# Two-layer adaptive-modulation network with feed-forward, attention and mLSTM blocks

A Trainium2 kernel in Tile, and a series of changes to it. Each change is traced through the code, then its result is given.

The kernel keeps 256 latent and 256 context tokens feature-major in SBUF and passes them through two layers of feed-forward, attention and mLSTM parts, each modulated by vectors computed from `c` and `c_ctx`. The operands of the large products are split into a high and a low float32r tile, and `mm3`, or a function such as `start`, `token_product` or `products` itself, multiplies the pairs on the PE into PSUM tiles of tags "mm" and "ps", eight banks in all. Weights arrive by DMA through the `RAW` tiles and are split into the seven `WB` slots of tag "w", while `start` overlaps the first modulation dots, on PE and DVE, with the first weight products. Side work such as the next normalisation and the later modulation dots is threaded in by `steps` and `side`. The tile framework's dependencies order reads and writes, and `pin` keeps chosen instructions in program order.

## The inputs

The reference program's inputs, by name, type and shape:

~~~text
x: float32 [1, 256, 1024]
c: float32 [1, 1024]
ctx: float32 [1, 256, 1024]
c_ctx: float32 [1024]
ada_w: float32 [2, 1024, 9216]
ada_b: float32 [2, 9216]
ln_g: float32 [2, 3, 1024]
ln_b: float32 [2, 3, 1024]
ffn_w_in: float32 [2, 2, 1024, 5632]
ffn_w_out: float32 [2, 2, 2816, 1024]
att_w_in: float32 [1, 1024, 1536]
att_q_gain: float32 [1, 128]
att_k_gain: float32 [1, 128]
att_w_out: float32 [1, 1024, 1024]
ml_w_in: float32 [1, 1024, 3088]
ml_gate_b: float32 [1, 16]
ml_conv_w: float32 [1, 3, 1024]
ml_conv_b: float32 [1, 1024]
ml_norm_g: float32 [1, 1024]
ml_w_out: float32 [1, 1024, 1024]
~~~

## The kernel

This version passes the check below. Parts that the changes do not touch are left out, as marked.

~~~python
import math
from contextlib import ExitStack
import numpy as np
import concourse.bass as bass
import concourse.tile as tile
from concourse import mybir
F32 = mybir.dt.float32
F32R = mybir.dt.float32r
BF16 = mybir.dt.bfloat16
I32 = mybir.dt.int32
AF = mybir.ActivationFunctionType
ALU = mybir.AluOpType
AX = mybir.AxisListType
PSUM = bass.MemoryType.PSUM
P = 128
D = 1024
ND = D // P
T = 512
TL = 256
LAT = (0, 256)
CTX = (256, 512)
BOTH = (0, 512)
NF = 22
NFH = 11
ALPHA = (2.0 * 2) ** 0.25
LINE = 16
BLOCK = 64
SH = 16
SHM = 48
LN_EPS = 1e-5
RMS_EPS = 1e-6
HEADS = 8
MH = 4
QK_SCALE = 128.0 ** -0.5
BIG = 1.0e30
RAW = 3
WB = 7
NSTART = 4
PEDOT = {0: (0, 1), 1: (0, 1), 2: (1,), 3: (1,), 5: (1,)}
WARM = 5
EIGHTH = (2, 4)
FILLED = {6: (0, 1, 2), 7: (3, 4, 5)}
LEAD = 4
TAIL = 4
ATTU = 4
HELD = 2
OUTAT = {18: (0,), 19: (1,), 21: (2,), 23: (3,), 25: (4,), 26: (5,)}
AHEAD = 3
S1B = 5
SQPE = ()
SQA = (7,)
APD = (4, 5, 6, 7)
APA = (0, 1, 2, 3, 4, 5, 6, 7)
QB = 2
SCALE = ('gpsimd', 'vector', 'vector')
FINE = 4
FINE0 = 1
FINEATT = 6
RAWU = 3
MLU = 3
OAT = (2, 3, 4, 5, 6, 7, 7, 8)
RAWSTEP = {(0, 7): 'v', (1, 4): 'r'}
RAWX = 1
FAFTER = 2
LAG = 2
TURNAT = {3: 0, 5: 1, 9: 1, 12: 0}
QAHEAD = 1
SUMSAT = 4
FLIP = 56
BESIDE = {1: (), 2: (2, 3)}
PIECES = 4
DOTS = {
# ... lines 73 to 76 left out
TAILSTEP = {(0, 3, 1): 'bmccccccc', (1, 0, 2): 'c', (1, 0, 6): 'v', (1, 1, 9): 'rxxxxxxxx'}
MTAILSTEP = {(0, 7, 0): 'bmccccccc', (1, 0, 3): 'c', (1, 1, 0): 'v', (1, 6, 0): 'r', (1, 7, 0): 'xxxxxxxx'}
LASTROW = 9
LASTK = 6
MLASTSTEP = {(0, 7, 3): 'bmccccccc'}
LEADSTEP = {
# ... lines 83 to 85 left out
ATTSTEP = {(1, 1): 'mcccccccc', (3, 6): 'v', (5, 0): 'rxxxxxxxx'}
MLSTEP = {(1, 0): 'mcccccccc', (3, 4): 'v', (3, 7): 'rxxxxxxxx'}
MIXAT = 20
MLLEAD = 7
FILL = (-1, -1, 1, 7)
POOLD = (2, 3, 4, 5)
POOLA = (0, 1, 2, 3, 4, 5, 6)
MAGIC = float(0x5F3759DF - (1 << 22))
V_ADAB = 0
V_LNG = 144
V_LNB = 192
V_CONVW = 240
V_CONVB = 264
V_NORMG = 272
V_GATEB = 280
V_GAIN = 284
V_N = 320
C_ID = 0
C_MASK = 128
C_ROPE = C_MASK + 2 * TL
C_N = C_ROPE + 4 * P
def part_k(part, k):
    return k // 4 * 8 + part * 4 + k % 4
class Stream:
    def __init__(self, b, chunks, sh=0):
        self.b, self.chunks, self.kept = b, chunks, (None, None)
        self.sh = sh if callable(sh) else lambda c: sh
    def __call__(self, i, w=P):
        c, o = divmod(i * P, 1024)
        if self.kept[0] != c:
            self.kept = (c, self.b.chunk(self.chunks[c], self.sh(c)))
        h, l = self.kept[1]
        return h[:, o : o + w], l[:, o : o + w]
class Keep(Stream):
    def __init__(self, b, chunks, sh=0, seen=None):
        super().__init__(b, chunks, sh)
        self.all = dict([seen.kept]) if seen else {}
    def __call__(self, i, w=P):
        c, o = divmod(i * P, 1024)
        if c not in self.all:
            self.all[c] = self.b.chunk(self.chunks[c], self.sh(c))
        h, l = self.all[c]
        return h[:, o : o + w], l[:, o : o + w]
class Body:
    def __init__(self, ctx, tc, a, out):
        self.tc, self.nc, self.a, self.out = tc, tc.nc, a, out
        self.n = 0
        self.sp = ctx.enter_context(tc.tile_pool(name="sp", bufs=1))
        self.pp = ctx.enter_context(tc.tile_pool(name="pp", bufs=1, space=PSUM))
# ... lines 135 to 138 left out
    def t(self, shape, dt=F32, tag=None, bufs=None, pool=None):
        self.n += 1
        kw = {"bufs": bufs} if bufs else {}
        return (pool or self.sp).tile(list(shape), dt, name=f"t{self.n}", tag=tag or f"u{self.n}", **kw)
    def tmp(self, w=512):
        return self.t([P, 512], tag="tmp", bufs=6)[:, :w]
    def small(self, w=16):
        return self.t([P, 16], tag="small", bufs=18)[:, :w]
    def mm(self):
        return self.t([P, 512], tag="mm", bufs=6, pool=self.pp)
    def ps(self):
        return self.t([P, 512], tag="ps", bufs=2, pool=self.pp)
# ... lines 151 to 158 left out
    def pair(self, dt=F32R, sh=0, n=1024):
        w = self.t([P, 2 * 1024 + BLOCK], dt, tag="w", bufs=WB)
        return [w[:, i * 1024 + sh : i * 1024 + sh + n] for i in range(2)]
    def chunk(self, src, sh=0):
        r = self.raw(src)
        h, l = self.pair(sh=sh)
        self.split(r, h, l)
        return h, l
    def split(self, x, h, l):
        self.behind(self.nc.scalar.copy(h, x))
        n = 1 if x.shape[-1] != 1024 else FINE if self.fine else FINE0
        for i in range(n):
            c = slice(i * 1024 // n, (i + 1) * 1024 // n)
            xs, hs, ls = (x, h, l) if n == 1 else (x[:, c], h[:, c], l[:, c])
            self.behind(self.nc.vector.tensor_tensor(out=ls, in0=xs, in1=hs.bitcast(F32), op=ALU.subtract))
    def behind(self, ins):
        last = self.fence.get(ins.ins.engine)
        if last is not None:
            edge = mybir.DependencyInfo(mybir.DependencyClass.NoSync, mybir.DependencyReason.DATA)
            self.tc.add_manual_dep(ins.ins, last.ins.name, edge, reason="behind the start")
    def mm3(self, out, w, x, first, last, pin=False, group=True):
        (wh, wl), (xh, xl) = w, x
        mm = lambda *k, **kw: self.nc.tensor.matmul(*k, skip_group_check=not group, **kw)
# ... lines 182 to 186 left out
    def x(self, d, g):
        return self.xh[:, d, g[0] : g[1]], self.xl[:, d, g[0] : g[1]]
    def rsqrt(self, v, w, eps, scale=1.0):
        x = self.small(w)
        self.nc.vector.tensor_scalar(x, v, 0.5 * scale, 0.5 * eps, ALU.mult, ALU.add)
        return self.rsqrt_half(x, w)
    def rsqrt_half(self, x, w, pin=lambda ins: ins):
        V = self.nc.vector
# ... lines 195 to 219 left out
    def silu_c(self):
        pool = ExitStack()
        self.n += 1
        p = pool.enter_context(self.tc.tile_pool(name=f"cp{self.n}", bufs=1, side="right"))
        self.cp = p
        self.cb = self.t([P, 2, D], pool=p)
        return pool
    def silu_load(self, pin=lambda ins: ins):
        for v in range(2):
            pin(self.nc.sync.dma_start(self.cb[:, v, :], self.a["c2"][v : v + 1, :].broadcast_to([P, D])))
    def silu_all(self):
        pool = self.silu_c()
        self.silu_load()
        self.silu()
        return pool
    def silu(self, pin=lambda ins: ins):
        for v in range(2):
            pin(self.nc.scalar.activation(self.cb[:, v, :], self.cb[:, v, :], AF.Silu))
# ... lines 238 to 248 left out
    def setup_last(self):
        self.pin(self.nc.sync.dma_start(self.vec, self.a["vec"]))
        self.pin(self.nc.sync.dma_start(self.ident, self.a["const"][:, C_ID : C_ID + P]))
    def ada_load(self, layer, dt):
        if (layer, dt // ND) not in self.mod:
            self.mod[layer, dt // ND] = self.t([P, 2, ND])
        r = self.t([P, 1024], tag="ada", bufs=PIECES, pool=self.cp)
        self.nc.sync.dma_start(r, self.a["ada_w"][layer, dt])
        return r
# ... lines 258 to 265 left out
    def ada(self, layer, dt, vecs=(0, 1)):
        r = self.ada_load(layer, dt)
        for v in vecs:
            self.ada_dot(r, layer, dt, v)
    def flush(self):
        while self.waiting:
            r, layer, dt, vecs = self.waiting.pop(0)
            for v in vecs:
                self.ada_dot(r, layer, dt, v)
    def modv(self):
        return self.t([P, 2, ND], tag="modv", bufs=12)
    def mod_part(self, layer, ch, vs, ds):
        c = V_ADAB + layer * 72 + ch * 8
        n = vs.stop - vs.start
        return self.mod[layer, ch][:, vs, ds], self.vec[:, None, c + ds.start : c + ds.stop].broadcast_to([P, n, ds.stop - ds.start])
    def shift_(self, layer, ch, vs=slice(0, 2), ds=slice(0, ND), o=None):
        o = self.modv() if o is None else o
        m, b = self.mod_part(layer, ch, vs, ds)
        self.nc.vector.tensor_tensor(out=o[:, vs, ds], in0=m, in1=b, op=ALU.add)
        return o
    def scale1(self, layer, ch, vs=slice(0, 2), ds=slice(0, ND), o=None):
        o = self.modv() if o is None else o
        m, b = self.mod_part(layer, ch, vs, ds)
        self.nc.vector.scalar_tensor_tensor(o[:, vs, ds], m, 1.0, b, ALU.add, ALU.add)
        return o
    def half_gate(self, layer, ch, n=2):
        o = self.shift_(layer, ch, slice(0, n))
        self.nc.vector.tensor_scalar(o[:, :n], o[:, :n], 0.5, None, ALU.mult)
        return o
    def ln_cols(self, layer, i):
        c = layer * 24 + i * 8
        return self.vec[:, V_LNG + c : V_LNG + c + 8], self.vec[:, V_LNB + c : V_LNB + c + 8]
    def ln_mod(self, layer, i, mod, n=2):
        V = self.nc.vector
# ... lines 300 to 321 left out
    def pin(self, ins):
        return self.tc.keep_in_program_order(ins)
    def advance(self, i):
        if next(self.running[i], self) is self:
            self.running.pop(i)
    def steps(self, text):
        for c in text:
            if c in "bB":
                self.running.append(self.begin(LAT if c == "b" else CTX))
            else:
                self.advance(len(self.running) - 1 if c.isupper() else 0)
# ... lines 333 to 433 left out
    def modulate(self, z, d, g, c, e, eng):
        t0, t1 = g
        x = self.tmp(t1 - t0)
        xh = self.xh[:, d, t0:t1]
        self.nc.scalar.activation(xh, z, AF.Identity, bias=e, scale=c)
        self.nc.scalar.activation(x, z, AF.Identity, bias=e, scale=c)
        eng.tensor_tensor(out=self.xl[:, d, t0:t1], in0=x, in1=xh.bitcast(F32), op=ALU.subtract)
    def residual(self, n, pin=lambda ins: ins):
        for _ in range(min(n, len(self.later))):
            z, a, b, r = self.later.pop(0)
            if b is None:
                self.nc.scalar.activation(z, z, AF.Copy, scale=a)
            else:
                pin(self.nc.vector.scalar_tensor_tensor(z, z, a, r, ALU.mult, ALU.mult))
                self.nc.scalar.activation(z, z, AF.Identity, bias=b)
    def ffn_g(self, j, pa, pu, g, raw=False):
# ... lines 450 to 471 left out
        self.split(sl, gh[:, t0:t1], gl[:, t0:t1])
    def fast_operands(self, st):
        n = ND // 2 * TL
        x = self.t([P, 6 * n], F32R, pool=st)
        self.t([P, FLIP], pool=st)
        self.made = [[x[:, (2 * i + p) * n : (2 * i + p + 1) * n].rearrange("p (k f) -> p k f", f=TL) for p in range(2)] for i in range(3)]
    def fast_sums(self, i):
        V = self.nc.vector
        lo, up = slice(2 * i, 2 * i + 2), slice(ND // 2 + 2 * i, ND // 2 + 2 * i + 2)
        made = lambda k: [x[:, lo, :] for x in self.made[k]]
        def at(ks, g):
            return self.xh[:, ks, g[0] : g[1]], self.xl[:, ks, g[0] : g[1]]
        def whole(ks, g):
            o = self.tmp().rearrange("p (k f) -> p k f", k=2)
            h, l = at(ks, g)
            V.tensor_tensor(out=o, in0=h.bitcast(F32), in1=l.bitcast(F32), op=ALU.add)
            return o
        a, b = whole(lo, LAT), whole(lo, CTX)
        V.tensor_tensor(out=a, in0=a, in1=b, op=ALU.subtract)
        self.split(a, *at(lo, CTX))
        c = whole(up, CTX)
        V.tensor_tensor(out=b, in0=c, in1=b, op=ALU.subtract)
        self.split(b, *made(1))
        V.scalar_tensor_tensor(a, a, -1.0, c, ALU.mult, ALU.subtract)
        self.split(a, *made(0))
        d = whole(up, LAT)
        V.scalar_tensor_tensor(d, a, -1.0, d, ALU.mult, ALU.subtract)
        self.split(d, *made(2))
    def fast_in(self, j, w_in, st):
        nc, V, S = self.nc, self.nc.vector, self.nc.scalar
        half = 4 * P
        t4 = self.made[2]
        if j == NFH:
            w = self.t([P, 2 * 1024 + BLOCK], F32R, tag="w", bufs=WB)
            t4 = [w[:, FLIP + i * 1024 : FLIP + (i + 1) * 1024].rearrange("p (k f) -> p k f", f=TL) for i in range(2)]
            for i in range(2):
                S.copy(t4[i], self.made[2][i].bitcast(F32))
        r0, r1 = (self.raw(w_in[2 * j + i]) for i in range(2))
        sums = self.t([P, 4 * half], tag="sums", bufs=1, pool=st)
        part = lambda x, i: x[:, i * half : (i + 1) * half]
        a11, a21, a12, a22 = part(r0, 0), part(r0, 1), part(r1, 0), part(r1, 1)
        s1, s2, s4, s3 = (part(sums, i) for i in range(4))
        add = lambda o, x, y: V.tensor_tensor(out=o, in0=x, in1=y, op=ALU.add)
        ws = [self.pair(sh=SH, n=half)] + [self.pair(sh=SH) for _ in range(3)]
        self.split(a11, *ws[0])
        self.split(r1, *ws[1])
        add(s1, a21, a22)
        add(s2, s1, a11)
        add(s4, s2, a12)
        add(s3, a11, a21)
        self.split(sums[:, : 2 * half], *ws[2])
        self.split(sums[:, 2 * half :], *ws[3])
        w = {n: [part(x, i) for x in ws[p]] for n, p, i in (
            ("a11", 0, 0), ("a12", 1, 0), ("a22", 1, 1), ("s1", 2, 0), ("s2", 2, 1), ("s4", 3, 0), ("s3", 3, 1),
        )}
        of = lambda k0, g: lambda k: self.x(k0 + k, g)
        made = lambda i: lambda k: [x[:, k, :] for x in self.made[i]]
        def product(o, name, x, first, last):
            for k in range(ND // 2):
                c = slice(k * P, (k + 1) * P)
                self.mm3(o, [y[:, c] for y in w[name]], x(k), first and k == 0, last and k == ND // 2 - 1, group=False)
        x, yv, z = self.mm()[:, :TL], self.mm(), self.mm()[:, :TL]
        y, v = yv[:, :TL], yv[:, TL:]
        a, u = self.tmp(), self.tmp()
        product(x, "a11", of(0, LAT), True, False)
        S.copy(a[:, :TL], x)
        product(y, "a12", of(ND // 2, LAT), True, True)
        product(v, "s1", of(0, CTX), True, False)
        S.copy(u[:, TL:], v)
        product(x, "s2", made(0), False, False)
        S.copy(a[:, TL:], x)
        product(z, "a22", lambda k: [x[:, k, :] for x in t4], True, True)
        S.copy(u[:, :TL], z)
        product(v, "s4", of(ND // 2, CTX), False, True)
        V.tensor_tensor(out=a, in0=a, in1=yv, op=ALU.add)
        S.activation(a, a, AF.Silu)
        product(x, "s3", made(1), False, True)
        u2 = u.rearrange("p (n f) -> p n f", n=2)
        V.scalar_tensor_tensor(u2, x[:, None, :].broadcast_to([P, 2, TL]), -1.0, u2, ALU.mult, ALU.subtract)
        V.tensor_tensor(out=a, in0=a, in1=u, op=ALU.mult)
        gh, gl = self.gt[j] = tuple(self.t([P, self.gw], F32R, tag=k, bufs=self.gn, pool=self.gp) for k in ("gh", "gl"))
        self.split(a, gh, gl)
    def ffn(self, layer, s, gate, groups, side, start=None, cpool=None):
        nc, V = self.nc, self.nc.vector
        li = layer * 2 + s
        allg = BOTH
        call = lambda *k: side.get(k, lambda: None)()
        with self.tc.tile_pool(name=f"ffn{li}", bufs=1) as gp:
            self.gp, self.gt, self.gw, self.gn = gp, {}, T, NFH
            done = 0
            if start:
                start(self)
                done = NSTART
            def unit_in(j, w, g, steps={}, ks=range(ND), ps=None, xs={}):
                n = g[1] - g[0]
                pa, pu = ps or (self.mm(), self.mm())
                for k in ks:
                    for part, o in ((0, pa), (1, pu)):
                        self.mm3(o[:, :n], w(part_k(part, k)), xs.get(k) or self.x(k, g), k == 0, k == ND - 1)
                    self.steps(steps.get((j, k), ""))
                if ks[-1] < ND - 1:
                    return pa, pu
                self.ffn_g(j, pa, pu, g)
            def unit_out(hf, d, w, g, steps={}):
                t0, t1 = g
                y = self.mm()
                for i in range(NFH):
                    gh, gl = self.gt[hf * NFH + i]
                    self.mm3(y[:, : t1 - t0], w(d * NFH + i), (gh[:, t0:t1], gl[:, t0:t1]), i == 0, i == NFH - 1)
                    self.steps(steps.get((int(g == CTX), d - (ND - TAIL), i), ""))
                for gg in groups:
                    if gg[0] >= t0 and gg[1] <= t1:
                        v = 0 if gg[0] == 0 else 1
                        z = self.h[:, d, gg[0] : gg[1]]
                        V.scalar_tensor_tensor(z, y[:, gg[0] - t0 : gg[1] - t0], gate()[:, v, d : d + 1], z, ALU.mult, ALU.add)
                        if hf:
                            self.add_sum(gg, d)
            w_in, w_out = self.a["ffn_in"][li], self.a["ffn_out"][li]
            stream = lambda j: Stream(self, [w_in[2 * j + i] for i in range(2)])
            for hf in range(2):
                js = list(range(hf * NFH, (hf + 1) * NFH))[0 if hf else done :]
                if hf == 0 and not start:
                    first = js[:LEAD]
                    ws = {j: Keep(self, [w_in[2 * j + i] for i in range(2)], SH) for j in first}
                    assert len(self.running) == 1
                    k0, k1 = range(ND // 2), range(ND // 2, ND)
                    for j in first[:-1]:
                        unit_in(j, ws[j], LAT, LEADSTEP[li])
                    j = first[-1]
                    ps = unit_in(j, ws[j], LAT, ks=k0)
                    assert not self.running
                    xs = {}
                    for k in BESIDE[li]:
                        xs[k] = [self.t([P, self.gw], F32R, tag=t, bufs=self.gn, pool=gp)[:, FLIP : FLIP + TL] for t in ("gh", "gl")]
                        for o, x in zip(xs[k], self.x(k, CTX)):
                            nc.scalar.copy(o, x.bitcast(F32))
                    pc = unit_in(first[0], ws[first[0]], CTX, ks=k0, xs=xs)
                    ws[j](ND)
                    unit_in(first[0], ws[first[0]], CTX, ks=k1, ps=pc)
                    unit_in(j, ws[j], LAT, ks=k1, ps=ps)
                    for j in first[1:]:
                        unit_in(j, ws[j], CTX)
                    for j in first:
                        call("in", j)
                    js = js[LEAD:]
                fast = cpool is not None and hf == 1
                for j in js:
                    if fast:
                        self.fast_in(j, w_in, st)
                        continue
                    unit_in(j, stream(j), allg)
                    assert not self.running
                    if j >= LEAD + FAFTER:
                        self.fine = False
                    call("in", j)
                    self.residual(2, self.pin)
                if not hf:
                    self.residual(len(self.later))
                w = Stream(self, [w_out[hf * NFH + i] for i in range(NFH)])
                body = ND - TAIL if hf else ND
                if fast:
                    more.close()
                    cpool = self.silu_all()
                for d in range(body):
                    if cpool and not hf and d == SUMSAT:
                        self.flush()
                        cpool.close()
                        self.n += 1
                        more = ExitStack()
                        st = more.enter_context(self.tc.tile_pool(name=f"st{self.n}", bufs=1, side="right"))
                        self.fast_operands(st)
                    unit_out(hf, d, w, allg)
                    if cpool and not hf and d >= SUMSAT and d - SUMSAT < 2:
                        self.fast_sums(d - SUMSAT)
                    call("out", hf, d)
                if body < ND:
                    w = Keep(self, w.chunks, SH, w)
                    self.fine = True
                    for g in groups:
                        for d in range(body, ND):
                            unit_out(hf, d, w, g, TAILSTEP)
                    self.steps('B')
        return cpool
    def ffn_last(self, layer, gate):
        nc, V, S, a = self.nc, self.nc.vector, self.nc.scalar, self.a
        pin = self.pin
        w_in = a["ffn_in"][layer * 2 + 1]
        with self.tc.tile_pool(name="ffnl", bufs=1) as gp:
            t = lambda shape, dt=F32, **k: self.t(shape, dt, pool=gp, **k)
            self.gp, self.gt, self.gw, self.gn = gp, {}, TL, NF
            self.spare = gp
            rows = [self.h[:, 4 * i : 4 * i + 4, TL:T] for i in range(2)]
            for i in range(2):
                nc.sync.dma_start(rows[i], a["ln_row"][i : i + 1].broadcast_to([P, 4, TL]))
            stream = lambda j: Stream(self, [w_in[2 * j + i] for i in range(2)], SH)
            def unit_in(j, g, steps={}):
                n = g[1] - g[0]
                w, pa, pu = stream(j), self.mm(), self.mm()
                for k in range(ND):
                    for part, o in ((0, pa), (1, pu)):
                        self.mm3(o[:, :n], w(part_k(part, k)), self.x(k, g), k == 0, k == ND - 1)
                    self.steps(steps.get((j, k), ""))
                return pa, pu
            ps = [unit_in(j, (TL, T + 2), RAWSTEP) for j in range(RAWU)]
            for j, p in enumerate(ps):
                if j == RAWX:
                    self.steps(8 * "x")
                self.ffn_g(j, *p, LAT, True)
            assert not self.running
            row, old = t([P, D]), t([P, 2, D])
            sums = t([P, 2, LINE])
            mean = [sums[:, i, 2:3] for i in range(2)]
            def turned(n):
                if n == 0:
                    assert not self.later
                    V.tensor_tensor(
                        out=old[:, 1, :].rearrange("p (d f) -> p d f", d=ND), in0=self.ident[:, None, :].broadcast_to([P, ND, P]),
                        in1=gate()[:, 0, :, None].broadcast_to([P, ND, P]), op=ALU.mult,
                    )
                o, (tt, i) = self.ps(), divmod(n % 4 if n < 2 else n - 2, 2)
                c = slice(i * 512, (i + 1) * 512)
                if n < 2:
                    nc.tensor.matmul(o, self.ones, old[:, 1, c], start=True, stop=True)
                    S.copy(row[:, c], o)
                    return
                for d in range(4):
# ... lines 698 to 701 left out
            for j in range(RAWU, NF):
                self.ffn_g(j, *unit_in(j, LAT), LAT)
                self.residual(2)
                if j >= LEAD + FAFTER:
# ... lines 706 to 710 left out
            def weights(k):
                r, m = self.raw(a["ffn_last"][k]), self.small(1)
                V.scalar_tensor_tensor(r, r, 1.0, row, ALU.mult, ALU.mult, accum_out=m)
                V.tensor_scalar(m, m, -1.0 / D, None, ALU.mult)
                h, l = ws[k] = self.pair()
                S.activation(h, r, AF.Identity, bias=m)
                V.scalar_tensor_tensor(l, r, m, h.bitcast(F32), ALU.add, ALU.subtract)
            def products(k, tt, blocks):
                gs = [x[:, tt * P : (tt + 1) * P] for x in self.gt[k]]
                for g, w in ((0, 0), (0, 1), (1, 0)):
                    for o, i, n, k0, k1 in blocks:
                        pin(nc.tensor.matmul(
                            o, gs[g], ws[k][w][:, i : i + n], start=k == k0 and g == w == 0, stop=k == k1 - 1 and g == 1,
                        ))
# ... lines 725 to 734 left out
            for tt in range(2):
# ... lines 736 to 759 left out
                for n, (_, i, w, *_) in enumerate(blocks):
                    c = slice(i, i + w)
                    pin(V.scalar_tensor_tensor(by(z[:, c]), by(scaled[n]), r, at(1, c), ALU.mult, ALU.add))
                    (nc.scalar, nc.scalar, nc.sync)[n].dma_start(self.out[tt, :, c], z[:, c])
    def mix_unit(self, gate, groups, d, w, g, base, ks, total, steps={}):
        t0, t1 = g
        y = self.mm()
# ... lines 767 to 770 left out
    def mix_sum(self, gate, groups, d, y, g, total):
        V = self.nc.vector
        t0, t1 = g
        for gg in groups:
            if gg[0] >= t0 and gg[1] <= t1:
# ... lines 776 to 778 left out
                if total:
                    self.add_sum(gg, d)
    def token_product(self, o, ws, w, tt, step=lambda k: None, ks=range(ND)):
        c = slice(tt * P, (tt + 1) * P)
        mm = self.nc.tensor.matmul
# ... lines 784 to 789 left out
    def attention(self, gate, side):
        nc, V, S, a = self.nc, self.nc.vector, self.nc.scalar, self.a
        with self.tc.tile_pool(name="att", bufs=1) as gp:
# ... lines 793 to 801 left out
            acc, ws = {}, {}
            def part(blk, tt, step=lambda k: None, ks=range(ND)):
                if blk not in ws:
                    ws[blk] = Keep(self, [a["att_in"][blk, i] for i in range(2)], SHM)
# ... lines 806 to 809 left out
            def evac(blk, tts):
# ... lines 811 to 825 left out
                return [lambda i=i: turn(blk, tts, i, min(m, n - i), qs) for i in range(0, n, m)]
            def turn(blk, tts, i, m, qs):
                w, c = len(tts) * P, slice(tts[0] * P, (tts[-1] + 1) * P)
                h0 = (blk - 1) * 4 + i
                tp = self.ps()
                for k in range(m):
                    for j, q in enumerate(qs):
                        self.pin(nc.tensor.transpose(tp[:, k * w + j * P : k * w + (j + 1) * P], q[:, i + k, :], self.ident))
                tp = tp[:, : m * w].rearrange("p (k f) -> p k f", f=w)
                if tts[0] == 0:
                    tab = tabs[0 if blk else 1]
                    u, x = (self.tmp(m * w).rearrange("p (k f) -> p k f", f=w) for _ in range(2))
                    cs = [tab[:, k, None, :].broadcast_to([P, m, w]) for k in range(2)]
                    V.tensor_tensor(out=u, in0=tp, in1=cs[0], op=ALU.mult)
                    for k in range(2):
                        r, q = slice(k * 64, k * 64 + 64), slice(64 - k * 64, P - k * 64)
                        V.tensor_tensor(out=x[r], in0=tp[q], in1=cs[1][q], op=ALU.mult)
                    o = qT[:, h0 : h0 + m, c] if blk else u
                    V.tensor_tensor(out=o, in0=u, in1=x, op=ALU.add)
                    if not blk:
                        self.split(u, *(x[:, i : i + m, c] for x in kT))
                elif blk:
                    S.activation(qT[:, h0 : h0 + m, c], tp, AF.Copy, scale=gq)
                else:
                    h, l = (x[:, i : i + m, c] for x in kT)
                    S.activation(h, tp, AF.Copy, scale=gk)
                    V.scalar_tensor_tensor(l, tp, gk, h.bitcast(F32), ALU.mult, ALU.subtract)
            def queries(hd):
                if hd < HEADS:
                    qs[hd] = [t([P, T], F32R, tag=k, bufs=QB) for k in ("qh", "ql")]
                    self.split(qT[:, hd, :], *qs[hd])
# ... lines 857 to 913 left out
            def turns(n, most=2):
                for _ in range(most):
                    if wait and wait[0][0] <= n:
                        wait.pop(0)[1]()
            def done(n, blk, tts, lag=LAG):
                wait.extend((n + lag + i, f) for i, f in enumerate(evac(blk, tts)))
            n = 0
            for tiles in ((0, 1), (2, 3)):
# ... lines 922 to 944 left out
            for tt in range(2):
                for blk in (4, 5):
# ... lines 947 to 949 left out
                    if (blk, tt) == (4, 1):
                        turns(n + LAG, len(wait))
                        queries(0)
                    turns(n)
# ... lines 954 to 995 left out
    def mlstm(self, gate, side):
        nc, V, S, a = self.nc, self.nc.vector, self.nc.scalar, self.a
        with self.tc.tile_pool(name="ml", bufs=1) as gp:
# ... lines 999 to 1179 left out
            ys = [self.mm() for _ in range(MLU)]
            for ks in (range(ND - 2), range(ND - 2, ND)):
                for d in range(MLU):
                    for k in ks:
                        self.mm3(ys[d][:, :TL], w(d * ND + k), self.x(k, LAT), k == 0, k == ND - 1)
            for d in range(MLU):
# ... lines 1186 to 1190 left out
    def gate_rows(self, gs, t, ng, ex, lf, sm, kd):
# ... lines 1192 to 1196 left out
        V.memset(one, 1.0)
        S.activation(ng[64:P], ex[64:P], AF.Ln, bias=one[64:P])
        V.scalar_tensor_tensor(lf, gs[64:P], 0.0, ng[64:P], ALU.min, ALU.subtract)
        nc.gpsimd.memset(sm, 0.0)
        F, B = slice(0, 4), slice(32, 36)
        def scan(out, x, init, op):
            V.tensor_tensor_scan(out, x, x, init, op, ALU.bypass)
# ... lines 1204 to 1214 left out
        V.tensor_tensor(out=m0, in0=m0, in1=m1, op=ALU.max)
        cm = self.tmp(TL)[0:64]
        nc.gpsimd.memset(cm, 0.0)
        scan(cm[F], kd[F, 0:TL], m0[F], ALU.max)
        scan(cm[B][:, ::-1], kd[B, 0:TL][:, ::-1], m0[B], ALU.max)
        em = t([64, TL])
        V.tensor_tensor(out=em, in0=sm[:, 0:TL], in1=cm, op=ALU.add)
        S.activation(em, em, AF.Exp, scale=-1.0)
        self.cm = t([P, TL], F32R)
        S.copy(self.cm[0:64], cm)
        V.tensor_tensor(out=self.cm[64:P], in0=cm, in1=self.cm[0:64].bitcast(F32), op=ALU.subtract)
        def columns():
            tp = self.ps()
            for i, x in enumerate([kd[:, i * P : (i + 1) * P] for i in range(4)] + [em[:, i * P : (i + 1) * P] for i in range(2)]):
                self.pin(nc.tensor.transpose(tp[:, i * 64 : (i + 1) * 64], x, self.ident[0:64, 0:64]))
            kt = t([P, 6, 64])
            V.tensor_copy(kt, tp[:, : 6 * 64].rearrange("p (n f) -> p n f", f=64))
            self.kd, self.em = kt[:, 0:4], kt[:, 4:6]
        return columns
def start(b):
    nc, pin = b.nc, b.pin
    V, S = nc.vector, nc.scalar
    mm = lambda *k, **kw: pin(nc.tensor.matmul(*k, **kw))
    dma = lambda *k: pin(nc.sync.dma_start(*k))
    acc = [b.mm() for _ in range(6)] + [b.ps()]
    dots = b.ps()
    ec = b.cols[:, BLOCK:].rearrange("p (d c v) -> p d c v", d=ND, c=2)
    raws, blocks, ws, rows, xs = {}, {}, {}, {}, {}
    def load_dots(d):
        if d < ND:
            raws[d] = b.pair(F32)
            chs = PEDOT.get(d, ())
            for ch in range(2):
                if ch not in chs:
                    dma(raws[d][ch], b.a["ada_w"][0, ch * ND + d])
            blocks[d] = []
            for i, ch in enumerate(chs):
                r, n = raws[d][ch], len(chs) * P
                dma(r, b.a["ada_p"][list(PEDOT).index(d), i])
                blocks[d] += [r[:, k * n : (k + 1) * n] for k in range(ND // len(chs))]
    def load(d):
        if d < ND:
            dma(b.h[:, d, :], b.a["xt"][:, d, :])
            r = b.t([P, 1024], tag="raw", bufs=RAW)[:, : 7 * P]
            dma(r, b.a["start_in"][d][:, : 7 * P])
            ws[d] = [r] + b.pair(n=7 * P)
    def cast(d):
        pin(S.copy(ws[d][1], ws[d][0]))
    def by_pe(d):
        if d in PEDOT:
            n = len(PEDOT[d]) * P
            o, rows[d] = dots[0:2, :n], b.tmp(n)[0:2]
            for k in range(ND):
                mm(o, b.ct[:, k, :], blocks[d][k], start=k == 0, stop=k == ND - 1)
            pin(S.copy(rows[d], o))
    def turn(d):
        if d in PEDOT:
            chs = PEDOT[d]
            o = dots[:, TL + 4 * d : TL + 4 * d + 4].rearrange("p (c v) -> p c v", c=2)
            for i, ch in enumerate(chs):
                mm(o[:, ch, :], rows[d][:, i * P : (i + 1) * P], b.two, start=True, stop=True)
            if d == 0:
                biased(d, slice(0, 2), o)
                return
            for ch in chs:
                pin(S.activation(ec[:, d, ch, :], o[:, ch, :], AF.Identity, bias=b.b01[:, d, ch : ch + 1]))
    def biased(d, chs, x):
        n = chs.stop - chs.start
        pin(V.tensor_tensor(out=ec[:, d, chs], in0=x[:, chs], in1=b.b01[:, d, chs, None].broadcast_to([P, n, 2]), op=ALU.add))
    def by_dve(d):
        chs = [ch for ch in range(2) if d < ND and ch not in PEDOT.get(d, ())]
        if chs:
            z = b.tmp().bitcast(BF16)
            for ch in chs:
                for v in range(2):
                    pin(V.scalar_tensor_tensor(z, raws[d][ch], 1.0, b.cb[:, v, :], ALU.mult, ALU.mult, accum_out=ec[:, d, ch, v : v + 1]))
            biased(d, slice(chs[0], chs[-1] + 1), ec[:, d])
    def modulated(d):
        jobs = []
        for v, g in enumerate((LAT, CTX)):
            z, x, xh = b.h[:, d, g[0] : g[1]], b.tmp(TL), b.xh[:, d, g[0] : g[1]]
            jobs.append((z, x, xh, ec[:, d, 0, v : v + 1], ec[:, d, 1, v : v + 1], b.xl[:, d, g[0] : g[1]]))
            b.later.append((z, ALPHA, None, None))
        for i in range(2):
            for v, (z, x, xh, e, c, _) in enumerate(jobs):
                o = x if i else xh
                if d == 0 and v and not i:
                    pin(V.tensor_scalar(o, z, c, e, ALU.mult, ALU.add))
                else:
                    last = pin(S.activation(o, z, AF.Identity, bias=e, scale=c))
        b.fence = {last.ins.engine: last} if d == ND - 1 else {}
        xs[d] = [(l, x, xh) for _, x, xh, _, _, l in jobs]
    def low(l, x, h):
        return pin(V.tensor_tensor(out=l, in0=x, in1=h.bitcast(F32), op=ALU.subtract))
    eighth = []
    def load_eighth():
        r = b.t([P, 1024], tag="raw", bufs=RAW)
        dma(r.rearrange("p (d f) -> p d f", d=ND), b.a["start_in"].rearrange("d p f -> p d f")[:, :, 7 * P :])
        eighth[:] = [r] + b.pair()
    def fill(d):
        c = slice(d * P, (d + 1) * P)
        for i, (w, x) in enumerate(((1, 0), (1, 1), (2, 0))):
            mm(dots, eighth[w][:, c], b.x(d, BOTH)[x], start=not d and not i, stop=d == ND - 1 and i == 2)
    def products(d, i):
        w, x = ((1, 0), (1, 1), (2, 0))[i]
        for n, o in enumerate(acc):
            mm(o, ws[d][w][:, n * P : (n + 1) * P], b.x(d, BOTH)[x], start=not d and not i, stop=d == ND - 1 and i == 2)
    load_dots(0)
    load(0)
    load_dots(1)
    b.silu_load(pin)
    load(1)
    load_dots(2)
    b.setup_last()
    for _ in range(WARM):
        mm(dots[:, :TL], b.ones, b.ones[:, None, :].broadcast_to([P, 2, P]), start=True, stop=True)
    by_pe(0)
    cast(0)
    turn(0)
    by_pe(1)
    modulated(0)
    low(ws[0][2], ws[0][0], ws[0][1])
    b.silu(pin)
    for d in range(ND):
        n = d + 1
        load(d + 2)
        load_dots(d + 3)
        if d == EIGHTH[0]:
            load_eighth()
        if n < ND:
            cast(n)
        if d == EIGHTH[1]:
            pin(S.copy(eighth[1], eighth[0]))
        if d:
            by_pe(n)
        for k in FILLED.get(d, ()):
            fill(k)
        products(d, 0)
        for x in xs[d]:
            last = low(*x)
        turn(n)
        if n < ND:
            modulated(n)
        if not d:
            by_dve(d + 2)
        if n < ND:
            low(ws[n][2], ws[n][0], ws[n][1])
        if d:
            by_dve(d + 2)
        if d == EIGHTH[1]:
            low(eighth[2], eighth[0], eighth[1])
        for i in range(1, 3):
            products(d, i)
    fill(ND - 2)
    fill(ND - 1)
    b.fence[last.ins.engine] = last
    for j in range(NSTART):
        b.ffn_g(j, *(acc + [dots])[2 * j : 2 * j + 2], BOTH)
def emit(ctx, tc, a, out):
    b = Body(ctx, tc, a, out)
    nc, V, S = b.nc, b.nc.vector, b.nc.scalar
    b.setup()
    b.setup_rest()
    cpool = b.silu_c()
    both2 = (0, 1)
    queue = [(0, p, both2) for p in range(16, 72)]
    later = [(1, p, both2) for p in range(40)] + [(1, p, (0,)) for p in range(40, 72)]
    made = {}
    def once(key, f):
        def get():
            if key not in made:
                made[key] = f()
            return made[key]
        return get
    def side(key, coef, keep=(True, True), nxt=True, alone=False, dots={}):
        def pop():
            for _ in range(3 if len(queue) > 40 else 2):
                if queue:
                    b.ada(*queue.pop(0))
        def some(n):
            b.flush()
            for _ in range(min(n, len(later))):
                layer, dt, vecs = later.pop(0)
                b.waiting.append((b.ada_load(layer, dt), layer, dt, vecs))
        get = once(key, coef)
        b.begin = lambda g: b.norm(g, get, keep[0 if g == LAT else 1], nxt, alone)
        s = {}
        for j in range(NF):
            s["in", j] = (lambda j=j: some(dots.get(("in", j), 0))) if dots else pop
        for d in range(ND):
            s["out", 0, d] = (lambda d=d: some(dots.get(("out", 0, d), 0))) if dots else pop
            s["out", 1, d] = lambda d=d: some(dots.get(("out", 1, d), 0))
        return s
    both = (LAT, CTX)
    b.ffn(0, 0, once("g0", lambda: b.half_gate(0, 2)), both, side("n0", lambda: b.ln_mod(0, 0, (0, 3))), start)
    assert not queue
    cpool.close()
    b.attention(lambda: b.shift_(0, 5), side("n1", lambda: b.ln_mod(0, 1, (0, 6))))
    cpool = b.silu_all()
    cpool = b.ffn(0, 1, once("g1", lambda: b.half_gate(0, 8)), both, side("n2", lambda: b.ln_mod(0, 2, (1, 0)), dots=DOTS[1]), cpool=cpool)
    cpool = b.ffn(1, 0, once("g2", lambda: b.half_gate(1, 2)), both, side("n3", lambda: b.ln_mod(1, 0, (1, 3)), (True, False), dots=DOTS[2]), cpool=cpool)
    assert not later, len(later)
    b.flush()
    cpool.close()
    b.mlstm(lambda: b.shift_(1, 5, slice(0, 1)), side("n4", lambda: b.ln_mod(1, 1, (1, 6), 1), alone=True))
    b.ffn_last(1, once("g3", lambda: b.half_gate(1, 8, 1)))
_OUT = (2, P, D)
def _layout(inputs):
    f = lambda n: np.asarray(inputs[n])
    A = {}
    xt = np.concatenate([f("x")[0], f("ctx")[0]], axis=0).T
    A["xt"] = xt.reshape(ND, P, T).transpose(1, 0, 2)
    A["c2"] = np.stack([f("c")[0], f("c_ctx")])
    w = f("ada_w")[0, :, : 2 * D].reshape(ND, P, 2, ND, P)
    part = lambda d, chs: w[:, :, list(chs), d].reshape(len(chs), -1, P, len(chs) * P).transpose(0, 2, 1, 3).reshape(-1, P, 1024)
    A["ada_p"] = np.stack([np.resize(part(d, chs), (2, P, 1024)) for d, chs in PEDOT.items()])
    A["ada_w"] = f("ada_w").transpose(0, 2, 1).reshape(2, 72, P, D)
    c2t = A["c2"].reshape(2, ND, P).transpose(2, 1, 0)
    bias = f("ada_b")[0, : 2 * D].reshape(2 * ND, P).T
    A["first"] = np.concatenate([c2t.reshape(P, 2 * ND), bias, np.eye(P, 2, dtype=np.float32)], axis=1)
    w = f("ffn_w_in").reshape(4, ND, P, 2, NF, P).transpose(0, 4, 2, 1, 3, 5)
# ... lines 1436 to 1485 left out
def kernel(**inputs):
# ... lines 1487 to 1491 left out
    for name, x in _layout(inputs).items():
        x = np.ascontiguousarray(x)
        arrays[f"in_{name}"] = x
        a[name] = nc.dram_tensor(f"in_{name}", x.shape, mybir.dt.from_np(x.dtype), kind="ExternalInput").ap()
    out = nc.dram_tensor("out_0_dram", _OUT, F32, kind="ExternalOutput").ap()
# ... lines 1497 to 1502 left out
~~~

## The check

Each version is built for the chip and then run in the instruction-level simulator with its race detector on. The run must end, and the outputs must be finite and agree with the reference within bounds. A version can fail by a data race (a PSUM bank conflict among them), a semaphore race, a deadlock, NaN or inf, wrong values, a read of memory that it has not written, or a refusal by the build. The simulator fills memory that was never written with NaN and refuses most reads of bytes that still belong to an earlier tile. Tile gives a tile its slot at its first write; tiles of one tag take their slots in the order in which the code first writes them, while other ready work may be reordered; a deadlock over slots is found when the kernel is built.

## Change 1, to the kernel above

~~~diff
--- before.py
+++ after.py
@@ -600,12 +600,7 @@
                     j = first[-1]
                     ps = unit_in(j, ws[j], LAT, ks=k0)
                     assert not self.running
-                    xs = {}
-                    for k in BESIDE[li]:
-                        xs[k] = [self.t([P, self.gw], F32R, tag=t, bufs=self.gn, pool=gp)[:, FLIP : FLIP + TL] for t in ("gh", "gl")]
-                        for o, x in zip(xs[k], self.x(k, CTX)):
-                            nc.scalar.copy(o, x.bitcast(F32))
-                    pc = unit_in(first[0], ws[first[0]], CTX, ks=k0, xs=xs)
+                    pc = unit_in(first[0], ws[first[0]], CTX, ks=k0)
                     ws[j](ND)
                     unit_in(first[0], ws[first[0]], CTX, ks=k1, ps=pc)
                     unit_in(j, ws[j], LAT, ks=k1, ps=ps)
@@ -614,11 +609,7 @@
                     for j in first:
                         call("in", j)
                     js = js[LEAD:]
-                fast = cpool is not None and hf == 1
                 for j in js:
-                    if fast:
-                        self.fast_in(j, w_in, st)
-                        continue
                     unit_in(j, stream(j), allg)
                     assert not self.running
                     if j >= LEAD + FAFTER:
@@ -629,20 +620,8 @@
                     self.residual(len(self.later))
                 w = Stream(self, [w_out[hf * NFH + i] for i in range(NFH)])
                 body = ND - TAIL if hf else ND
-                if fast:
-                    more.close()
-                    cpool = self.silu_all()
                 for d in range(body):
-                    if cpool and not hf and d == SUMSAT:
-                        self.flush()
-                        cpool.close()
-                        self.n += 1
-                        more = ExitStack()
-                        st = more.enter_context(self.tc.tile_pool(name=f"st{self.n}", bufs=1, side="right"))
-                        self.fast_operands(st)
                     unit_out(hf, d, w, allg)
-                    if cpool and not hf and d >= SUMSAT and d - SUMSAT < 2:
-                        self.fast_sums(d - SUMSAT)
                     call("out", hf, d)
                 if body < ND:
                     w = Keep(self, w.chunks, SH, w)
~~~

The change removes the `BESIDE` copies of the context operands and the `fast_in` path with `fast_operands` and `fast_sums`, so both halves of `ffn` run `unit_in` while `cpool` stays open. Two things are to be checked: whether `cpool` fits beside the `ffn` pool and closes in order, and whether `xh` and `xl` hold the complete modulated `CTX` columns for every `unit_in` that reads them.

`cp` holds `cb`, [P, 2, D] in fp32, 8 KiB a partition, and the tag "ada" with `PIECES` = 4 slots of 4 KiB: 24 KiB with `side="right"`. On that side, beside the same gate tiles, the removed `st` pool took 24 KiB for `x` and 8 KiB for `sums`. No other right-side pool now opens between `cpool = b.silu_all()` and the last `cpool.close()`. `ffn` returns the same object twice, and `b.flush()` reads the remaining pieces before the close. The pool fits and closes once, in order.

`xs` defaults to `{}`, so `xs.get(k) or self.x(k, g)` takes the `xh` and `xl` columns that the copies were made from. `assert not self.running` stands before that read, so no generator begun by `steps` is unfinished. `fast_sums` was what replaced `CTX` columns by differences through `self.split(a, *at(lo, CTX))`; it no longer runs. `TAILSTEP` is passed only to the `unit_out` calls that end half 1, after every `unit_in`. Both halves read complete columns.

Verdict: it passes the check.

Result: the version passed the check.

## Change 2, to the kernel above

~~~diff
--- before.py
+++ after.py
@@ -36,7 +36,7 @@
 RAW = 3
 WB = 7
 NSTART = 4
-PEDOT = {0: (0, 1), 1: (0, 1), 2: (1,), 3: (1,), 5: (1,)}
+PEDOT = {0: (0, 1), 1: (1,), 2: (1,), 3: (1,), 4: (1,)}
 WARM = 5
 EIGHTH = (2, 4)
 FILLED = {6: (0, 1, 2), 7: (3, 4, 5)}
@@ -1239,7 +1239,7 @@
     acc = [b.mm() for _ in range(6)] + [b.ps()]
     dots = b.ps()
     ec = b.cols[:, BLOCK:].rearrange("p (d c v) -> p d c v", d=ND, c=2)
-    raws, blocks, ws, rows, xs = {}, {}, {}, {}, {}
+    raws, blocks, ws, xs = {}, {}, {}, {}
     def load_dots(d):
         if d < ND:
             raws[d] = b.pair(F32)
@@ -1260,35 +1260,35 @@
             ws[d] = [r] + b.pair(n=7 * P)
     def cast(d):
         pin(S.copy(ws[d][1], ws[d][0]))
+    def first_by_pe():
+        o, row = dots[0:2, :TL], b.tmp(TL)[0:2]
+        for k in range(ND):
+            mm(o, b.ct[:, k, :], blocks[0][k], start=k == 0, stop=k == ND - 1)
+        pin(S.copy(row, o))
+        for ch in range(2):
+            mm(summed(0)[:, ch, :], row[:, ch * P : (ch + 1) * P], b.two, start=True, stop=True)
+        biased(0, slice(0, 2), summed(0))
     def by_pe(d):
-        if d in PEDOT:
-            n = len(PEDOT[d]) * P
-            o, rows[d] = dots[0:2, :n], b.tmp(n)[0:2]
+        for i, ch in enumerate(PEDOT.get(d, ())):
             for k in range(ND):
-                mm(o, b.ct[:, k, :], blocks[d][k], start=k == 0, stop=k == ND - 1)
-            pin(S.copy(rows[d], o))
-    def turn(d):
-        if d in PEDOT:
-            chs = PEDOT[d]
-            o = dots[:, TL + 4 * d : TL + 4 * d + 4].rearrange("p (c v) -> p c v", c=2)
-            for i, ch in enumerate(chs):
-                mm(o[:, ch, :], rows[d][:, i * P : (i + 1) * P], b.two, start=True, stop=True)
-            if d == 0:
-                biased(d, slice(0, 2), o)
-                return
-            for ch in chs:
-                pin(S.activation(ec[:, d, ch, :], o[:, ch, :], AF.Identity, bias=b.b01[:, d, ch : ch + 1]))
+                mm(summed(d)[:, ch, :], blocks[d][k][:, i * P : (i + 1) * P], b.ct[:, k, :], start=k == 0, stop=k == ND - 1)
+    def summed(d):
+        return dots[:, TL + 4 * d : TL + 4 * d + 4].rearrange("p (c v) -> p c v", c=2)
+    def moved(d):
+        for ch in PEDOT.get(d, ()):
+            pin(S.activation(ec[:, d, ch, :], summed(d)[:, ch, :], AF.Identity, bias=b.b01[:, d, ch : ch + 1]))
     def biased(d, chs, x):
         n = chs.stop - chs.start
         pin(V.tensor_tensor(out=ec[:, d, chs], in0=x[:, chs], in1=b.b01[:, d, chs, None].broadcast_to([P, n, 2]), op=ALU.add))
-    def by_dve(d):
+    def by_dve(d, *parts):
         chs = [ch for ch in range(2) if d < ND and ch not in PEDOT.get(d, ())]
-        if chs:
-            z = b.tmp().bitcast(BF16)
-            for ch in chs:
+        for i in parts:
+            if i < len(chs):
+                z, ch = b.tmp().bitcast(BF16), chs[i]
                 for v in range(2):
                     pin(V.scalar_tensor_tensor(z, raws[d][ch], 1.0, b.cb[:, v, :], ALU.mult, ALU.mult, accum_out=ec[:, d, ch, v : v + 1]))
-            biased(d, slice(chs[0], chs[-1] + 1), ec[:, d])
+                if i == len(chs) - 1:
+                    biased(d, slice(chs[0], chs[-1] + 1), ec[:, d])
     def modulated(d):
         jobs = []
         for v, g in enumerate((LAT, CTX)):
@@ -1319,22 +1319,24 @@
         w, x = ((1, 0), (1, 1), (2, 0))[i]
         for n, o in enumerate(acc):
             mm(o, ws[d][w][:, n * P : (n + 1) * P], b.x(d, BOTH)[x], start=not d and not i, stop=d == ND - 1 and i == 2)
+    rows = [(v, slice(i, i + T), b.tmp()) for v in range(2) for i in (0, T)]
+    for v, c, r in rows:
+        dma(r[::32, :], b.a["c2"][v : v + 1, c].broadcast_to([4, T]))
     load_dots(0)
     load(0)
     load_dots(1)
-    b.silu_load(pin)
     load(1)
     load_dots(2)
     b.setup_last()
+    for v, c, r in rows:
+        pin(V.stream_shuffle(b.cb[:, v, c], r, [0] * 32))
+    b.silu(pin)
     for _ in range(WARM):
         mm(dots[:, :TL], b.ones, b.ones[:, None, :].broadcast_to([P, 2, P]), start=True, stop=True)
-    by_pe(0)
+    first_by_pe()
     cast(0)
-    turn(0)
-    by_pe(1)
     modulated(0)
     low(ws[0][2], ws[0][0], ws[0][1])
-    b.silu(pin)
     for d in range(ND):
         n = d + 1
         load(d + 2)
@@ -1345,24 +1347,26 @@
             cast(n)
         if d == EIGHTH[1]:
             pin(S.copy(eighth[1], eighth[0]))
-        if d:
+        if d > 1:
             by_pe(n)
         for k in FILLED.get(d, ()):
             fill(k)
         products(d, 0)
         for x in xs[d]:
             last = low(*x)
-        turn(n)
+        if d < 2:
+            by_pe(n)
+            by_dve(n, 0, 1)
+        else:
+            by_dve(n, 1)
+        moved(n)
         if n < ND:
             modulated(n)
-        if not d:
-            by_dve(d + 2)
-        if n < ND:
             low(ws[n][2], ws[n][0], ws[n][1])
-        if d:
-            by_dve(d + 2)
         if d == EIGHTH[1]:
             low(eighth[2], eighth[0], eighth[1])
+        if d:
+            by_dve(d + 2, 0)
         for i in range(1, 3):
             products(d, i)
     fill(ND - 2)
~~~

The change builds `b.cb` by DMA of `c2` into four partitions and `stream_shuffle`, takes the PE dots after d = 0 directly as columns, and splits `by_dve` under a new `PEDOT`. Two things are to be checked: whether every `ec` column is finished before `modulated` reads it, with `raws` fitting the `WB` slots, and whether `stream_shuffle` fills `b.cb` from nothing but written bytes of `r`.

`first_by_pe` finishes d = 0. `PEDOT` leaves `by_dve` channel 0 for d = 1 to 4 and both channels for d = 5 to 7. For d = 1 and 2, `by_pe(n)`, `by_dve(n, 0, 1)` and `moved(n)` stand before `modulated(n)`. From d = 3 on, part 0 is emitted one trip earlier, and part 1, where there is one, in the same trip ahead of `modulated(n)`. The seven `WB` slots hold at most six live tiles, in trip 4: `raws` 5, 6 and 7, `ws` 4 and 5, and `eighth`. This place holds.

Each `r` in `rows` is a new [128, 512] tile from `b.tmp()`. Its only writer is `dma(r[::32, :], ...)`, which fills partitions 0, 32, 64 and 96. `V.stream_shuffle(b.cb[:, v, c], r, [0] * 32)` takes all of `r` as its source, so 124 of 128 partitions were never written. The first shuffle, on the first tile of `rows`, is refused. The mask `[0] * 32` names only lane 0, and lane 0 of each 32 is written, so by the mask the missing partitions would not reach `b.cb`; the rule broken is the simulator's.

Verdict: it reads memory that it has not written, or goes out of bounds.

Result: the version read memory that it had not written, or went out of bounds.

~~~text
RuntimeError: Attempt to read data for sbuf tensor t17_89 (id: 13) accessed memory that's partially uninitialized
~~~

## Change 3, to the kernel above

~~~diff
--- before.py
+++ after.py
@@ -1239,7 +1239,7 @@
     acc = [b.mm() for _ in range(6)] + [b.ps()]
     dots = b.ps()
     ec = b.cols[:, BLOCK:].rearrange("p (d c v) -> p d c v", d=ND, c=2)
-    raws, blocks, ws, rows, xs = {}, {}, {}, {}, {}
+    raws, blocks, ws, xs = {}, {}, {}, {}
     def load_dots(d):
         if d < ND:
             raws[d] = b.pair(F32)
@@ -1261,23 +1261,23 @@
     def cast(d):
         pin(S.copy(ws[d][1], ws[d][0]))
     def by_pe(d):
-        if d in PEDOT:
-            n = len(PEDOT[d]) * P
-            o, rows[d] = dots[0:2, :n], b.tmp(n)[0:2]
+        for i, ch in enumerate(PEDOT.get(d, ())):
             for k in range(ND):
-                mm(o, b.ct[:, k, :], blocks[d][k], start=k == 0, stop=k == ND - 1)
-            pin(S.copy(rows[d], o))
-    def turn(d):
-        if d in PEDOT:
-            chs = PEDOT[d]
-            o = dots[:, TL + 4 * d : TL + 4 * d + 4].rearrange("p (c v) -> p c v", c=2)
-            for i, ch in enumerate(chs):
-                mm(o[:, ch, :], rows[d][:, i * P : (i + 1) * P], b.two, start=True, stop=True)
-            if d == 0:
-                biased(d, slice(0, 2), o)
-                return
-            for ch in chs:
-                pin(S.activation(ec[:, d, ch, :], o[:, ch, :], AF.Identity, bias=b.b01[:, d, ch : ch + 1]))
+                mm(summed(d)[:, ch, :], blocks[d][k][:, i * P : (i + 1) * P], b.ct[:, k, :], start=k == 0, stop=k == ND - 1)
+    def spread(v, o):
+        for i in range(2):
+            mm(o[i], b.two[:, v : v + 1].broadcast_to([2, P]), b.cb[0:2, 1, i * T : (i + 1) * T], start=True, stop=True)
+    def silu(v, o):
+        for i in range(2):
+            pin(S.activation(b.cb[:, v, i * T : (i + 1) * T], o[i], AF.Silu))
+    def summed(d):
+        return dots[:, TL + 4 * d : TL + 4 * d + 4].rearrange("p (c v) -> p c v", c=2)
+    def moved(d):
+        if d == 0:
+            biased(d, slice(0, 2), summed(d))
+            return
+        for ch in PEDOT.get(d, ()):
+            pin(S.activation(ec[:, d, ch, :], summed(d)[:, ch, :], AF.Identity, bias=b.b01[:, d, ch : ch + 1]))
     def biased(d, chs, x):
         n = chs.stop - chs.start
         pin(V.tensor_tensor(out=ec[:, d, chs], in0=x[:, chs], in1=b.b01[:, d, chs, None].broadcast_to([P, n, 2]), op=ALU.add))
@@ -1319,22 +1319,24 @@
         w, x = ((1, 0), (1, 1), (2, 0))[i]
         for n, o in enumerate(acc):
             mm(o, ws[d][w][:, n * P : (n + 1) * P], b.x(d, BOTH)[x], start=not d and not i, stop=d == ND - 1 and i == 2)
+    dma(b.cb[0:2, 1, :], b.a["c2"])
     load_dots(0)
     load(0)
     load_dots(1)
-    b.silu_load(pin)
     load(1)
     load_dots(2)
     b.setup_last()
     for _ in range(WARM):
         mm(dots[:, :TL], b.ones, b.ones[:, None, :].broadcast_to([P, 2, P]), start=True, stop=True)
+    spread(0, acc[0:2])
     by_pe(0)
+    spread(1, acc[5:7])
+    silu(0, acc[0:2])
     cast(0)
-    turn(0)
-    by_pe(1)
+    moved(0)
     modulated(0)
+    silu(1, acc[5:7])
     low(ws[0][2], ws[0][0], ws[0][1])
-    b.silu(pin)
     for d in range(ND):
         n = d + 1
         load(d + 2)
@@ -1350,17 +1352,17 @@
         for k in FILLED.get(d, ()):
             fill(k)
         products(d, 0)
+        if not d:
+            by_pe(n)
         for x in xs[d]:
             last = low(*x)
-        turn(n)
+        if not d:
+            by_dve(n)
+        moved(n)
         if n < ND:
             modulated(n)
-        if not d:
-            by_dve(d + 2)
-        if n < ND:
             low(ws[n][2], ws[n][0], ws[n][1])
-        if d:
-            by_dve(d + 2)
+        by_dve(d + 2)
         if d == EIGHTH[1]:
             low(eighth[2], eighth[0], eighth[1])
         for i in range(1, 3):
~~~

The change loads `c2` into two partitions of `b.cb`, spreads it through PSUM with matmuls against `b.two`, and computes the PE dots directly as columns. Two things are to be checked: whether both `spread` calls read `b.cb[0:2, 1, :]` before `silu(1, ...)` overwrites it, and whether the `acc` banks they borrow are read out before `products` starts accumulating there.

`dma(b.cb[0:2, 1, :], b.a["c2"])` puts row 0 of `c2` on partition 0 and row 1 on partition 1. Each `spread(v, o)` contracts these two partitions with column v of `b.two`, in two matmuls of 512 columns. Both calls are emitted before `silu(1, acc[5:7])`, whose input is what `spread(1, acc[5:7])` wrote. The Trainium skill's page "TensorE: Matmul & The Clock Gate" states that matmuls complete in program order, so the reads of `spread(0, acc[0:2])` are over as well. `silu(0, acc[0:2])` writes only `b.cb[:, 0]`. The rows stay whole until all four reads are done.

The borrowed tiles are `acc` 0, 1, 5 and 6, one 2 KiB bank each; `by_pe` writes only `dots`, the eighth bank. `silu(0, ...)` and `silu(1, ...)` read them before the loop, and the next writer is `products(0, 0)`, held by the write-after-read dependency on the same tiles. There `start=not d and not i` is true, so each bank is overwritten instead of added to. No spread value enters the sums.

Verdict: it passes the check.

Result: the version passed the check.

## Change 4, on top of change 3

~~~diff
--- before.py
+++ after.py
@@ -36,8 +36,8 @@
 RAW = 3
 WB = 7
 NSTART = 4
-PEDOT = {0: (0, 1), 1: (0, 1), 2: (1,), 3: (1,), 5: (1,)}
-WARM = 5
+PEDOT = {0: (0, 1), 1: (1,), 2: (1,), 4: (1,), 6: (1,)}
+WARM = 3
 EIGHTH = (2, 4)
 FILLED = {6: (0, 1, 2), 7: (3, 4, 5)}
 LEAD = 4
@@ -1323,6 +1323,7 @@
     load_dots(0)
     load(0)
     load_dots(1)
+    b.silu_load(pin)
     load(1)
     load_dots(2)
     b.setup_last()
~~~

The change gives `PEDOT` new entries, lowers `WARM` to 3, and adds `b.silu_load(pin)` after `load_dots(1)`. Two things are to be checked: whether `moved(6)` has read its columns of `dots` before `fill(0)` overwrites that bank, and whether `b.cb[0:2, 1, :]` holds the two rows of `c2`, one per partition, when each `spread` reads it.

The new `PEDOT` gives d = 6 channel 1. In trip 5, where n is 6, `by_pe(6)` writes columns 282 and 283 of `dots` and `moved(6)` reads them. `fill(0)` is emitted in trip 6, from `FILLED`, and its first matmul writes the same tile, so it waits for that read. This place holds.

`dma(b.cb[0:2, 1, :], b.a["c2"])` puts row 0 of `c2` on partition 0 and row 1 on partition 1. `b.silu_load(pin)` comes later and, for v = 1, writes `self.cb[:, v, :]` on all 128 partitions from row 1 alone. The bytes overlap, so this write is ordered after the first, and both stand before `spread`. Partitions 0 and 1 then carry the same row, `c_ctx`.

`spread(0, acc[0:2])` can only yield row 1 from two equal rows. `silu(0, acc[0:2])` stores its silu in `b.cb[:, 0]`, over the row 0 that `silu_load` had put there. Every `by_dve` product with v = 0, from channel 0 of d = 1 on, uses the context vector for the latent columns: finite, wrong values.

Verdict: it gives wrong values.

Result: the version gave wrong values.

~~~text
output 0 (1, 256, 1024): relative error 1.969e-01 (under 2e-2 is asked for); farthest at (0, 106, 450): -0.8803859949111938 for -3.150794267654419
~~~

## Change 5, on top of change 3

~~~diff
--- before.py
+++ after.py
@@ -36,8 +36,8 @@
 RAW = 3
 WB = 7
 NSTART = 4
-PEDOT = {0: (0, 1), 1: (0, 1), 2: (1,), 3: (1,), 5: (1,)}
-WARM = 5
+PEDOT = {0: (0, 1), 1: (1,), 2: (1,), 4: (1,), 6: (1,)}
+WARM = 3
 EIGHTH = (2, 4)
 FILLED = {6: (0, 1, 2), 7: (3, 4, 5)}
 LEAD = 4
@@ -1319,7 +1319,6 @@
         w, x = ((1, 0), (1, 1), (2, 0))[i]
         for n, o in enumerate(acc):
             mm(o, ws[d][w][:, n * P : (n + 1) * P], b.x(d, BOTH)[x], start=not d and not i, stop=d == ND - 1 and i == 2)
-    dma(b.cb[0:2, 1, :], b.a["c2"])
     load_dots(0)
     load(0)
     load_dots(1)
~~~

The change gives `PEDOT` new entries, lowers `WARM` to 3, and removes the DMA of `c2` into `b.cb[0:2, 1, :]` from `start`. Two things are to be checked: whether `b.cb[0:2, 1, :]` has been written with the rows of `c2` when `spread` reads it, and whether `moved(6)` has read its columns of `dots` before `fill(0)` overwrites that bank.

`cb` is made in `silu_c` by `self.t([P, 2, D], pool=p)`, which writes nothing, and `emit` calls it after `b.setup()` and `b.setup_rest()`. In `start` the removed line was the only writer of `b.cb[0:2, 1, :]` ahead of the matmuls. `load_dots` and `load` fill other tiles, `b.setup_last()` loads `vec` and `ident`, and the `WARM` matmuls read `b.ones`. `silu_load` is called only from `silu_all`, which `emit` reaches after `b.attention`.

`spread(0, acc[0:2])` is therefore the first access to `cb`. Its first matmul takes `b.cb[0:2, 1, 0:512]` as the moving operand, 2 by 512 values that nothing has written, and the read is refused there. On a chip the stale bytes would go through `silu(0, acc[0:2])` into `b.cb[:, 0]`, so the fault is real there too.

The other place holds: `moved(6)` is emitted in trip 5, `fill(0)` in trip 6, and the write of `dots` waits for the read. The run never gets that far, since `spread` stands before the loop.

Verdict: it reads memory that it has not written, or goes out of bounds.

Result: the version read memory that it had not written, or went out of bounds.

~~~text
RuntimeError: Attempt to read data for sbuf tensor t8_77 (id: 12) accessed memory that's uninitialized
~~~
